# A change to a kernel

A Trainium2 kernel in Tile for eight cores. Each change is traced through the code before it is run; then its result is given, and at the end why.

## The inputs

From the reference program:

~~~python
D_MODEL = 1024
BATCH = 1
SEQ = 1024
DEPTH = 2
EPS = 1e-6
N_EVEN = (DEPTH + 1) // 2
N_ODD = DEPTH // 2
CONV_WIDTH = D_MODEL // 2
CONV_KERNEL = 31
MLSTM_HEADS = 4
MLSTM_HEAD_DIM = (D_MODEL // 2) // MLSTM_HEADS
MLSTM_WIDTH = MLSTM_HEADS * MLSTM_HEAD_DIM
MLSTM_QK_CONV = 4
MLSTM_CHUNK = 64
EVEN_IN = 2 * CONV_WIDTH + 4 * MLSTM_WIDTH + 2 * MLSTM_HEADS
GLA_HEADS = 4
GLA_KEY_DIM = (D_MODEL // 2) // GLA_HEADS
GLA_VAL_DIM = D_MODEL // GLA_HEADS
GLA_KW = GLA_HEADS * GLA_KEY_DIM
GLA_VW = GLA_HEADS * GLA_VAL_DIM
GLA_GATE_RANK = 16
GLA_TAU = 16.0
GLA_CHUNK = 64
ODD_IN = 2 * GLA_KW + 2 * GLA_VW + GLA_GATE_RANK
FFN_HIDDEN = -(-8 * D_MODEL // (3 * 256)) * 256
kernel_name = "hybrid_conv_mlstm_gla_trunk"
~~~

The reference program's inputs, by name, type and shape, before any split over the cores:

~~~text
x: bfloat16 [1, 1024, 1024]
mix_norm_g: bfloat16 [2, 1024]
ffn_norm_g: bfloat16 [2, 1024]
ffn_w1: bfloat16 [2, 1024, 2816]
ffn_w3: bfloat16 [2, 1024, 2816]
ffn_w2: bfloat16 [2, 2816, 1024]
ev_w_in: bfloat16 [1, 1024, 3080]
ev_conv_w: bfloat16 [1, 31, 512]
ev_conv_b: bfloat16 [1, 512]
ev_ln_g: bfloat16 [1, 512]
ev_ln_b: bfloat16 [1, 512]
ev_qk_conv_w: bfloat16 [1, 4, 1024]
ev_qk_conv_b: bfloat16 [1, 1024]
ev_gate_b: bfloat16 [1, 8]
ev_head_g: bfloat16 [1, 512]
ev_w_out: bfloat16 [1, 1024, 1024]
od_w_in: bfloat16 [1, 1024, 3088]
od_gate_w2: bfloat16 [1, 16, 512]
od_gate_b: bfloat16 [1, 512]
od_head_g: bfloat16 [1, 1024]
od_w_out: bfloat16 [1, 1024, 1024]
final_norm_g: bfloat16 [1024]
~~~

## The kernel

This version passes the check below. Parts that the changes do not touch are left out, as marked.

~~~python
import math
import concourse.bass as bass
from concourse import mybir
from concourse import masks
from concourse.libnrt import PhysicalAddress, logical_to_physical_core_id
from concourse.kernels.custom_comms.subchip_allgather import get_dma_mask_from_physical
F32 = mybir.dt.float32
BF = mybir.dt.bfloat16
U8 = mybir.dt.uint8
ACT = mybir.ActivationFunctionType
OP = mybir.AluOpType
AX = mybir.AxisListType
ET = mybir.EngineType
P = 128
T = 1024
D = 1024
HID = 2816
NH = HID // 128
# ... lines 19 to 34 left out
def body(tc, ins, outs):
    nc = tc.nc
    cm = [
        tc.sbuf_pool(name="const", bufs=1),
        tc.sbuf_pool(name="keep", bufs=1),
# ... lines 40 to 44 left out
    const, keep, ffw, xp, work, psp = [c.__enter__() for c in cm]
# ... lines 46 to 54 left out
    class Exchanges:
# ... lines 56 to 79 left out
        def p2p(self, sends, sources, acquire):
            recv = self.sem()
            want = set()
            for arm in tc.SwitchCoreId([ET.Pool]):
# ... lines 84 to 88 left out
                want.add(sum(bin(get_dma_mask_from_physical(phys(arm, q), phys(arm, rank))).count("1") for q in sources(rank)))
            (count,) = want
            return lambda: self.cc.wait_inc(recv, count, acquire=acquire)
        def close(self):
            self.cm.__exit__(None, None, None)
# ... lines 94 to 96 left out
    def load(out, in_):
        d = nc.sync.dma_start(out=out, in_=in_)
        if gate[0] is not None:
# ... lines 100 to 102 left out
    xt = act.tile([P, 8, D], BF, name="xt", tag="xt")
# ... lines 104 to 143 left out
    xo = keep.tile([P, D], BF, name="xo")
    load(xo[:], x[bass.ds(pid * P, P), :])
    def bcast(ap1d, n, name):
        t = keep.tile([P, n], BF, name=name)
# ... lines 148 to 154 left out
    wo1 = [keep.tile([P, 4, D], BF, name="wo1%d" % i, tag=("wo", "wob")[i]) for i in range(2)]
# ... lines 156 to 158 left out
    class Pieces:
# ... lines 160 to 183 left out
        def load_x(self, count):
            if self.t4 is None:
# ... lines 186 to 204 left out
    nc.gpsimd.tensor_tensor(out=id2[:], in0=ident[:, 0:64], in1=ident[:, 64:128], op=OP.add)
# ... lines 206 to 217 left out
    def split(hi, lo, src):
        nc.vector.tensor_copy(hi, src)
        nc.vector.tensor_tensor(out=lo, in0=src, in1=hi, op=OP.subtract)
# ... lines 221 to 242 left out
    def pair_tiles(name):
        fTo = keep.tile([P, 8, 128], BF, name="fTo" + name, tag="fTo")
        XS = keep.tile([P, 2, 512], F32, name="XS" + name, tag="XS")
        RS = keep.tile([P, 3], F32, name="RS" + name, tag="RS")
# ... lines 247 to 249 left out
    def front(i):
# ... lines 251 to 254 left out
        junk = work.tile([P, D], BF, name="junk", tag="junk", bufs=1)
        nc.scalar.activation(out=junk[:], in_=xt[:, i, :], func=ACT.Square, scale=float(D ** -0.5), accum_out=st8[:, i : i + 1])
    def rs_half(hf):
        s = slice(4 * hf, 4 * hf + 4)
        nc.gpsimd.tensor_scalar(out=rs8[:, s], in0=st8[:, s], scalar1=EPS, scalar2=None, op0=OP.add)
        pow_rs(rs8[:, s])
        split(rsh[:, s], rsl[:, s], rs8[:, s])
    def rsr_half(hf):
        s = slice(4 * hf, 4 * hf + 4)
# ... lines 264 to 268 left out
    def fold(eng, a, b):
        if eng is nc.vector:
# ... lines 271 to 281 left out
    def vog_out(i2, pv):
        s = slice(2 * i2, 2 * i2 + 2)
# ... lines 284 to 300 left out
    def conv_th(cz):
        th = act.tile([64, 512], BF, name="th", tag="th", bufs=2)
        nc.scalar.activation(out=th[:], in_=cz[64:128, :], func=ACT.Tanh, scale=0.5)
        return cz, th
    def conv_u(hf, cz, th):
        for ph in range(2):
            nc.vector.scalar_tensor_tensor(
# ... lines 308 to 311 left out
                op0=OP.add,
# ... lines 313 to 326 left out
    def qk_bias(pq):
        xb_ = act.tile([P, 512], F32, name="xq", tag="cz", bufs=2)
        nc.vector.tensor_scalar(out=xb_[:], in0=pq[:], scalar1=prm[:, 41:42], scalar2=None, op0=OP.add)
        th = act.tile([P, 512], BF, name="tq", tag="tq", bufs=2)
        nc.scalar.activation(out=th[:], in_=xb_[:], func=ACT.Tanh, scale=0.5)
        return xb_, th
    def qk_silu(hf, xb_, th):
        return nc.vector.scalar_tensor_tensor(out=qo[:, 512 * hf : 512 * hf + 512], in0=th[:], scalar=1.0, in1=xb_[:], op0=OP.add, op1=OP.mult)
    def warm(n, rhs=None):
        rhs = zeros[:] if rhs is None else rhs
# ... lines 337 to 378 left out
    nc.vector.tensor_tensor(out=gt[:], in0=gt[:], in1=gb[:].unsqueeze(1).to_broadcast([P, 8, 2]), op=OP.add)
# ... lines 380 to 386 left out
    nc.scalar.activation(out=gl_[:], in_=gabs[:], func=ACT.Exp, scale=-1.0)
    nc.scalar.activation(out=gl_[:], in_=gl_[:], func=ACT.Ln, bias=1.0)
    nc.scalar.activation(out=tog, in_=tog, func=ACT.Tanh, scale=0.5)
# ... lines 390 to 393 left out
    nc.vector.tensor_tensor_scan(out=incl[:], data0=ones[:, 0:8], data1=logf[:], initial=0.0, op0=OP.mult, op1=OP.add)
# ... lines 395 to 402 left out
    split(ach[:], acl[:], acol[:])
# ... lines 404 to 439 left out
    for hf in range(2):
        t = slice(4 * hf, 4 * hf + 4)
        nc.gpsimd.tensor_tensor(out=md[hf][:], in0=Mbv[:, t, :], in1=big[:].unsqueeze(1).to_broadcast([P, 4, P]), op=OP.add)
        nc.gpsimd.tensor_tensor(out=md[hf][:], in0=md[hf][:], in1=acol[:, t].unsqueeze(2).to_broadcast([P, 4, P]), op=OP.subtract)
    def dw_off(j, hf):
        c0, c1 = max(128 * j + 128, 512 * hf), 512 * hf + 512
        nc.scalar.activation(out=DW[:, 1024 * j + c0 : 1024 * j + c1], in_=Mb[:, c0:c1], func=ACT.Exp, scale=-1.0, bias=acol[:, j : j + 1])
    def dw_diag(hf):
        t = slice(4 * hf, 4 * hf + 4)
        nc.scalar.activation(out=DW[:].rearrange("p (j c) -> p j c", c=1152)[:, t, 0:P], in_=md[hf][:], func=ACT.Exp, scale=-1.0)
# ... lines 450 to 467 left out
    def max_sum(hf, mj):
        w = 64
        while w > 1:
            nc.gpsimd.tensor_tensor(out=mj[:, :, 0:w], in0=mj[:, :, 0:w], in1=mj[:, :, w : 2 * w], op=OP.add)
            w //= 2
        nc.gpsimd.tensor_tensor(out=em[:, 4 * hf : 4 * hf + 4].unsqueeze(2), in0=mj[:, :, 0:1], in1=mj[:, :, 1:2], op=OP.add)
# ... lines 474 to 480 left out
    nc.gpsimd.tensor_tensor(out=em[:], in0=bcum[:], in1=em[:], op=OP.add)
# ... lines 482 to 491 left out
    def conv_dw(hf, ms=range(16), pcv=None):
        pcv = pcv or ps([P, 256])
        for m in ms:
            nc.tensor.matmul(pcv[:], lhsT=wd[:, m, :, :].rearrange("p a b -> p (a b)"), rhs=ust[:, 256 * hf + m : 256 * hf + m + 256], start=(m == 0), stop=(m == 15))
        return pcv
    def conv_bias(hf, pcv):
        o = slice(256 * hf, 256 * hf + 256)
        for ph in range(2):
            c = slice(64 * ph, 64 * ph + 64)
            if hf == 0:
                nc.scalar.activation(out=cc2[:, o, ph], in_=pcv[c, :], func=ACT.Identity, bias=prm[c, 32:33])
            else:
                nc.vector.tensor_scalar(out=cc2[:, o, ph], in0=pcv[c, :], scalar1=prm[c, 32:33], scalar2=None, op0=OP.add)
# ... lines 505 to 516 left out
    SC = 0.25 * float(128 ** -0.5)
    def score(j, c0, c1, on_act):
        score_out(score_mm(j, c0, c1), on_act)
# ... lines 520 to 523 left out
    def score_out(sc, on_act):
        pS, j, c0, c1 = sc
        w = c1 - c0
        o = slice(poff[j] + c0 - 128 * j, poff[j] + c1 - 128 * j)
        d = slice(1024 * j + c0, 1024 * j + c1)
        if on_act:
            a = 4608 + 512 * (nscr[0] % 6)
            nscr[0] += 1
            nc.scalar.activation(out=PTS[:, a : a + w], in_=pS[:, 0:w], func=ACT.Copy, scale=SC)
# ... lines 533 to 537 left out
    sqh = work.tile([P, 8, 64], BF, name="sqh", tag="junk", bufs=1)
# ... lines 539 to 548 left out
    def av_out(hf):
        p = po[hf]
        s = slice(4 * hf, 4 * hf + 4)
# ... lines 552 to 559 left out
        nc.vector.scalar_tensor_tensor(out=hn[:, s, :], in0=tog[:, s, :], scalar=1.0, in1=hm[:], op0=OP.add, op1=OP.mult)
        na = 4 if hf == 0 else 2
        for ii in range(na):
            i = 4 * hf + ii
            nc.scalar.activation(out=sqh[:, i, :], in_=hn[:, i, :], func=ACT.Square, accum_out=ss1[:, i : i + 1])
# ... lines 565 to 567 left out
        for ii in range(na, 4):
            i = 4 * hf + ii
            nc.vector.scalar_tensor_tensor(out=sqh[:, i, :], in0=hn[:, i, :], scalar=1.0, in1=hn[:, i, :], op0=OP.mult, op1=OP.mult, accum_out=ss1[:, i : i + 1])
        yield
        split(payh[:, s, 64], payh[:, s, 65], ss1[:, s])
        yield
    catT = keep.tile([P, 8, 128], BF, name="catT1", tag="catT")
# ... lines 575 to 591 left out
    nc.scalar.activation(out=em[:], in_=em[:], func=ACT.Exp, scale=-1.0)
# ... lines 593 to 603 left out
    nc.scalar.activation(out=PTS[:, 7680:8192], in_=rccf, func=ACT.Identity, scale=1.0 / 512, accum_out=cst[:, 0:1])
    nc.gpsimd.tensor_scalar(out=cst[:, 1:2], in0=cst[:, 0:1], scalar1=-float(512 ** -0.5), scalar2=None, op0=OP.mult)
    nc.scalar.activation(out=PTS[:, 7680:8192], in_=rccf, func=ACT.Square, scale=float(512 ** -0.5), bias=cst[:, 1:2], accum_out=cst[:, 2:3])
# ... lines 607 to 610 left out
    nc.gpsimd.tensor_scalar(out=cst[:, 3:4], in0=cst[:, 2:3], scalar1=EPS, scalar2=None, op0=OP.add)
# ... lines 612 to 627 left out
    for r in range(4):
        nc.scalar.activation(out=catT[:, r, :], in_=pun[:, r, :], func=ACT.Silu, scale=prm[:, 43 + r : 44 + r], bias=prm[:, 47 + r : 48 + r])
    OPC = [(0, 512), (512, 768), (768, 1024)]
    def op_mm(py, catT, wo, rs, pieces=range(3)):
# ... lines 632 to 635 left out
    def resid(py, res, rs, n, xn, xb, st2):
        c = slice(512 * n, 512 * n + 512)
        for o in (xb, xn):
            if o is None:
                continue
            if rs is None:
                nc.vector.tensor_tensor(out=o[:, c], in0=py[:], in1=res[:, c], op=OP.add)
            else:
                nc.vector.scalar_tensor_tensor(out=o[:, c], in0=py[:], scalar=rs, in1=res[:, c], op0=OP.mult, op1=OP.add)
        junk = work.tile([P, D], BF, name="junk", tag="junk", bufs=1)
        nc.scalar.activation(out=junk[:, 0:512], in_=xn[:, c], func=ACT.Square, scale=float(D ** -0.5), accum_out=st2[:, n : n + 1])
    def rs_of(sa, sb):
        rs = keep.tile([P, 1], F32, name="rs1", tag="rs1", bufs=2)
        nc.vector.tensor_scalar(out=rs[:], in0=sa, scalar1=sb, scalar2=EPS, op0=OP.add, op1=OP.add)
        pow_rs(rs[:])
        return rs
    def outproj(py, mm, res, l, name):
        xn = keep.tile([P, D], F32, name="xr" + name, tag="xa")
        xb = work.tile([P, D], BF, name="xb", tag="xb")
        st2 = work.tile([P, 2], F32, name="st2", tag="st2")
        fT = keep.tile([P, 8, 128], BF, name="fT" + name, tag="fT")
        def add(j):
            a, b = OPC[j]
            nc.vector.tensor_tensor(out=xb[:, a:b], in0=py[j][:], in1=res[:, a:b], op=OP.add)
# ... lines 660 to 665 left out
        def evac(j, pt, k):
# ... lines 667 to 670 left out
            else:
                nc.scalar.activation(out=fT[:, k, :], in_=o, func=ACT.Copy, scale=g)
        mm(0)
        add(0)
        mm(1)
        add(1)
# ... lines 677 to 683 left out
        add(2)
# ... lines 685 to 692 left out
        for (a, b), p in zip(OPC, py):
            nc.vector.tensor_tensor(out=xn[:, a:b], in0=p[:], in1=res[:, a:b], op=OP.add)
# ... lines 695 to 697 left out
            junk = work.tile([P, D], BF, name="junk", tag="junk", bufs=1)
            nc.scalar.activation(out=junk[:, 0:512], in_=xn[:, a : a + 512], func=ACT.Square, scale=float(D ** -0.5), accum_out=st2[:, a // 512 : a // 512 + 1])
        return xn, fT, st2
# ... lines 701 to 704 left out
    nc.vector.tensor_reduce(out=s4[:], in_=ssv, axis=AX.XY, op=OP.add)
    nc.vector.tensor_scalar(out=s4[:], in0=s4[:], scalar1=1.0 / 128, scalar2=EPS, op0=OP.mult, op1=OP.add)
# ... lines 707 to 719 left out
    def ffn(pcs, fT, st_in, xin, pair, open_group, after, cuts, name, hook):
        exA, fTo, XS, RS = pair
        gT = keep.tile([P, 2, NC, 128], BF, name="gT" + name, tag="gT")
        wait_f = exA.p2p(lambda rank: [(rank ^ 1, fTo[:], fT[:])], lambda rank: [rank ^ 1], [fTo[:]])
        pabs = {}
        def mm(j, own):
            if own:
                pabs[j] = ps([P, 2, 2, 128])
            for wi_ in range(2):
                w = pcs.tiles[2 * (j // 2) + wi_]
                c = slice(128 * (j % 2), 128 * (j % 2) + 128)
# ... lines 731 to 745 left out
        split(hl[:, 0, 0:1], hl[:, 1, 0:1], rs[:])
# ... lines 747 to 749 left out
        exA.close()
        split(hl[:, 0, 1:2], hl[:, 1, 1:2], RS[:, 2:3])
        rr = keep.tile([P, 2, 128], F32, name="rr", tag="rr")
# ... lines 753 to 761 left out
        ex, GT = open_group()
        hook(0)
        def post(i):
            j0, j1 = GP[i]
            acq = [GT[t][:, NC * h + j0 : NC * h + j1, :] for t in range(2) for h in range(2)]
            def sends(rank):
                m = rank % 2
                o = slice(NC * m + j0, NC * m + j1)
                return [(r, GT[t][:, o, :], gT[:, t ^ m, j0:j1, :]) for r in (rank ^ 1, rank) for t in range(2)]
            return ex.p2p(sends, lambda rank: [rank, rank, rank ^ 1, rank ^ 1], acq)
# ... lines 772 to 803 left out
        xn = keep.tile([P, 2, 512], F32, name="xf" + name, tag="xb")
        xn_all.append(xn)
        pend = []
        pys = {}
        def run(t, a, b, pieces):
# ... lines 809 to 819 left out
            if 2 in pieces:
                pend.append((t, a, b, py, XS[:, t, a:b], RS[:, t : t + 1], xn[:, t, a:b], ex))
        for t in range(2):
            mine = [c for c in cuts if c[0] == t]
            for phase in ([(0, 1), (2,)] if t == 0 else [(0, 1, 2)]):
                for c in mine:
                    run(*c, phase)
        after(*pend.pop())
        return xn
# ... lines 829 to 842 left out
    def halves(t, B):
        return t.rearrange("p (b two c) -> p b two c", two=2, c=B)
    def consts2():
        gp.tensor_copy(Wk[:, 0, :], tri[:])
        gp.tensor_tensor(out=Wk[:, 1, :], in0=ones[:], in1=tri[:], op=OP.subtract)
        for n_, B in ((2, 64), (3, 32)):
            blockdiag(B)
            gp.tensor_copy(halves(Wk[:, n_, :], B)[:, :, 0, :], halves(lb[:], B)[:, :, 0, :])
            gp.tensor_copy(halves(Wk[:, n_, :], B)[:, :, 1, :], halves(tb[:], B)[:, :, 1, :])
        gp.tensor_copy(bm[:], tb[:])
        blockdiag(16)
        gp.tensor_scalar(out=halves(Wb[:], 16)[:, :, 0, :], in0=halves(lb[:], 16)[:, :, 0, :], scalar1=-1.0, scalar2=None, op0=OP.mult)
        gp.tensor_copy(halves(Wb[:], 16)[:, :, 1, :], halves(tb[:], 16)[:, :, 1, :])
# ... lines 856 to 859 left out
    fb = tc.sbuf_pool(name="ffb", bufs=1, reuse_waits="tile")
    ffb = fb.__enter__()
    def load_b(pcs, n):
        while len(pcs.tiles) < len(pcs.src) and n:
            pcs.load(ffb, 1, "b%d" % len(pcs.tiles))
            n -= 1
    def tiles_GT(name):
        return [ffb.tile([P, NH, 128], BF, name="GT%s%d" % (name, t)) for t in range(2)]
    w2v_ = ins["od_w_in"][0].rearrange("(k p) n -> p k n", p=P)
    w2 = keep.tile([P, 8, 384], BF, name="w2")
    wgl = keep.tile([P, 4, 16], BF, name="wgl")
# ... lines 871 to 895 left out
    wo2 = [keep.tile([P, 4, D], BF, name="wo2%d" % i, tag=("wo", "wob")[i]) for i in range(2)]
    wov = ins["od_w_out"][0].rearrange("(r p) n -> p r n", p=P)
    nT = [keep.tile([P, 512], BF, name="nT%d" % n) for n in range(2)]
    nR = keep.tile([P, 2, 18], BF, name="nR")
    hR = hp.tile([P, 8, 2, 18], BF, name="hR")
    xres = keep.tile([P, 2, 512], F32, name="xres")
# ... lines 902 to 907 left out
    st2f = keep.tile([P, 3], F32, name="st2f")
# ... lines 909 to 912 left out
    def gather(t, a, b, py, xin, rs, xn, ex):
# ... lines 914 to 916 left out
        nc.vector.scalar_tensor_tensor(out=xb[:, a:b], in0=py[:], scalar=rs, in1=xin, op0=OP.mult, op1=OP.add)
# ... lines 918 to 923 left out
        gate[0] = ex.send(h2[t][:, :, a:b], nT[t][:, a:b], **AG)
        nc.vector.scalar_tensor_tensor(out=xn, in0=py[:], scalar=rs, in1=xin, op0=OP.mult, op1=OP.add)
        junk = work.tile([P, D], BF, name="junk", tag="junk", bufs=1)
        c = CUT0.index((t, a, b))
        nc.scalar.activation(out=junk[:, 0 : b - a], in_=xn, func=ACT.Square, scale=float(D ** -0.5), accum_out=st2f[:, c : c + 1])
        if b == 512 and t == 1:
# ... lines 930 to 935 left out
            nc.vector.tensor_tensor(out=st2f[:, 1:2], in0=st2f[:, 1:2], in1=st2f[:, 2:3], op=OP.add)
# ... lines 937 to 939 left out
            gate[0] = ex.send(hR[:].rearrange("p r t c -> p r (t c)"), nR[:].rearrange("p t c -> p (t c)"), **AG)
            xa = xn_all[0]
            ex.p2p(lambda rank: [(rank - rank % 2 + q, xres[:, rank % 2, :], xa[:, q, :]) for q in range(2)], lambda rank: [rank, rank ^ 1], [xres[:]])()
            ex.close()
    def open0():
        GT = tiles_GT("0")
# ... lines 946 to 991 left out
    def z_out(pv, r):
        t = slice(r, r + 3, 2)
# ... lines 994 to 1000 left out
    def logits(hf):
# ... lines 1002 to 1007 left out
        nc.scalar.activation(out=ab[:], in_=ab[:], func=ACT.Exp, scale=-1.0)
# ... lines 1009 to 1013 left out
    def gate_exp(hf):
        t = slice(4 * hf, 4 * hf + 4)
        ers[hf] = act.tile([P, 4, 128], F32, name="er", tag="f32", bufs=3)
        nc.scalar.activation(out=ers[hf][:], in_=zt[:, t, 128:256], func=ACT.Exp, scale=-1.0)
    def gate_sig(hf):
        er = ers[hf]
        nc.scalar.activation(out=er[:], in_=er[:], func=ACT.Ln, bias=1.0)
        nc.scalar.activation(out=er[:], in_=er[:], func=ACT.Exp, scale=-1.0)
    def gate_mul(hf):
        t = slice(4 * hf, 4 * hf + 4)
# ... lines 1024 to 1038 left out
    def kinds(hf):
        for i in range(4 * hf, 4 * hf + 4):
            pe = ps([P, 4, 128])
            nc.tensor.matmul(pe[:], lhsT=la[:, i, :], rhs=Wk[:], start=True, stop=True)
            nc.scalar.activation(out=EX[:, i, :, :], in_=pe[:], func=ACT.Exp, scale=IT)
# ... lines 1044 to 1051 left out
    def base(hf, clb):
        s = slice(4 * hf, 4 * hf + 4)
        for e, sc in ((eb[1], -IT), (eb[0], IT)):
            nc.scalar.activation(out=e[:, s, :], in_=clb[:], func=ACT.Exp, scale=sc)
    def mul(out, a, b, eng=nc.vector):
        eng.tensor_tensor(out=out, in0=a, in1=b, op=OP.mult)
    def mul_kb(hf):
        t = slice(4 * hf, 4 * hf + 4)
        mul(kb[:, t, :], k3[:, t, :], EX[:, t, 1, :])
    def mul_qb(hf):
        t = slice(4 * hf, 4 * hf + 4)
        mul(qb[:, t, :], q3[:, t, :], EX[:, t, 0, :], nc.gpsimd)
    def mul_k(hf):
        t = slice(4 * hf, 4 * hf + 4)
# ... lines 1066 to 1069 left out
    def mul_q(hf, eng):
        t = slice(4 * hf, 4 * hf + 4)
# ... lines 1072 to 1075 left out
    def dec_out(hf):
        t = slice(4 * hf, 4 * hf + 4)
        nc.vector.tensor_copy(dec[:, t].unsqueeze(2), EX[:, t, 0, 127:128])
    def mul_bk(hf):
        t = slice(4 * hf, 4 * hf + 4)
        mul(bk[:, t, :], k3[:, t, :], eb[1][:, t, :])
    def mul_bq(hf, eng):
        t = slice(4 * hf, 4 * hf + 4)
# ... lines 1084 to 1106 left out
    def near_out(hf, pB):
        s = slice(4 * hf, 4 * hf + 4)
# ... lines 1109 to 1115 left out
    def states(hf, pkv):
        for ii in range(4 if hf == 0 else 3):
            i = 4 * hf + ii
            Sn = act.tile([P, 128], F32, name="S", tag="S", bufs=3)
            if Sf[0] is None:
                nc.vector.tensor_copy(Sn[:], pkv[:, ii, :])
            else:
                nc.vector.scalar_tensor_tensor(out=Sn[:], in0=Sf[0][:], scalar=dec[:, i : i + 1], in1=pkv[:, ii, :], op0=OP.mult, op1=OP.add)
# ... lines 1124 to 1136 left out
    def o_out(hf, pos):
        t = slice(4 * hf, 4 * hf + 4)
        sq2 = act.tile([P, 4, 128], BF, name="sq2", tag="sq2")
        def square(ii):
            i = 4 * hf + ii
            nc.scalar.activation(out=sq2[:, ii, :], in_=pos[ii // 2][:, ii % 2, :], func=ACT.Square, accum_out=ss2[:, i : i + 1])
# ... lines 1143 to 1151 left out
        split(pay2[:, t, 128], pay2[:, t, 129], ss2[:, t])
    A, B = range(4), range(4, 8)
# ... lines 1154 to 1157 left out
    nc.vector.tensor_reduce(out=ssg[:].rearrange("p (q t) -> p q t", t=2), in_=hv[:, :, :, :, 0:2], axis=AX.XY, op=OP.add)
    nc.scalar.activation(out=rsg[:], in_=ssg[:], func=ACT.Ln, bias=eps_t[:])
    nc.scalar.activation(out=rsg[:], in_=rsg[:], func=ACT.Exp, scale=-0.5)
    for t in range(2):
        nc.vector.tensor_tensor(out=glr[:, t::2, :], in0=hv[:, :, t, 0, 2:18], in1=hv[:, :, t, 1, 2:18], op=OP.add)
    nc.vector.tensor_tensor(out=glb[:], in0=glr[:], in1=rsg[:].unsqueeze(2).to_broadcast([P, 8, 16]), op=OP.mult)
    gl_t(0)
    split(rsh2[:], rsl2[:], rsg[:])
# ... lines 1166 to 1184 left out
    z_out(pv02, 0)
    pe1 = kinds(1)
    mul_kb(0)
    mul_k(0)
    dec_out(0)
    mul_qb(0)
    mul_q(0, nc.gpsimd)
    clb1 = base_clip(pe1)
    ktrans(0)
    mul_bk(0)
    mul_bq(0, nc.vector)
    pv13 = z_mm(1)
    base(1, clb1)
    mul_kb(1)
    mul_qb(1)
    mul_q(1, nc.gpsimd)
    mul_k(1)
    dec_out(1)
    z_out(pv46, 4)
    ktrans(1)
    pA0 = far_mm(0)
    pB0 = near_mm(0)
    far_out(0, pA0)
    z_out(pv13, 1)
    pv57 = z_mm(5, None, (0,))
    pkv0 = kv_mm(0)
    z_mm(5, pv57, (1,))
    gate_exp(0)
    st = states(0, pkv0)
    next(st)
    mul_bk(1)
    next(st)
    mul_bq(1, nc.vector)
    next(st)
    next(st)
    gate_sig(0)
    gate_mul(0)
    pA1 = far_mm(1)
    pB1 = near_mm(1)
    z_out(pv57, 5)
    far_out(1, pA1)
    pkv1 = kv_mm(1)
    near_out(0, pB0)
    gate_exp(1)
    st = states(1, pkv1)
    next(st)
    near_out(1, pB1)
    next(st)
    next(st)
    gate_sig(1)
    gate_mul(1)
    po0 = o_mm(0)
    o_out(0, po0)
    po1 = o_mm(1)
    warm(10)
    o_out(1, po1)
    gate[0] = ex3.send(rc2[:], pay2[:], **A2A)
    ff1.load_x(1)
    r4 = act.tile([P, 4], F32, name="r4")
    ssv = rc2[:].rearrange("p (h a) o -> p h a o", a=2)[:, :, :, 128:130]
    nc.vector.tensor_reduce(out=r4[:], in_=ssv, axis=AX.XY, op=OP.add)
    nc.scalar.activation(out=r4[:], in_=r4[:], func=ACT.Ln, scale=1.0 / (256 * 128), bias=eps_t[:])
    nc.scalar.activation(out=r4[:], in_=r4[:], func=ACT.Exp, scale=-0.5, bias=lnb[:])
    cat2 = act.tile([P, 8, 128], BF, name="cat2", tag="la")
    for h in range(4):
        nc.vector.tensor_scalar(out=cat2[:, 2 * h : 2 * h + 2, :], in0=rc2[:, 2 * h : 2 * h + 2, 0:128], scalar1=r4[:, h : h + 1], scalar2=None, op0=OP.mult)
    warm(5, rc2[:, 0:3, :].rearrange("p a b -> p (a b)"))
    catT2 = keep.tile([P, 8, 128], BF, name="catT2", tag="catT")
    pts = []
    for b in range(2):
        pt = ps([P, 4, 128], BF)
        for rr in range(4):
            nc.tensor.transpose(pt[:, rr, :], cat2[:, 4 * b + rr, :], ident[:])
        pts.append(pt)
    for b in range(2):
        g = prm[:, 56 + 4 * b : 60 + 4 * b].unsqueeze(2).to_broadcast([P, 4, 128])
        nc.vector.tensor_tensor(out=catT2[:, 4 * b : 4 * b + 4, :], in0=pts[b][:], in1=g, op=OP.mult)
    py2 = [ps([P, b - a]) for a, b in OPC]
    x3, fT1, sty = outproj(py2, lambda j: op_mm(py2, catT2, wo2, range(8), [j]), xres[:].rearrange("p a b -> p (a b)"), 1, "2")
    m2.__exit__(None, None, None)
# ... lines 1265 to 1275 stand in the diff
        recv = ex.cc.sems[3 + t]
        for arm in tc.SwitchCoreId([ET.Pool]):
            rank = arm.logical % 8
            pa = PhysicalAddress.from_phys(phys(arm, 0), node_id=arm.node_id_4)
            mask = get_dma_mask_from_physical(arm.pa.phys, pa.phys)
            if rank:
                ex.cc.remote_dma(f[:, rank // 2, rank % 2, a:b], fo[t][:, a:b], remote_sem=recv, pid=pa.pnc, routing_id=pa.rid, dma_engine_mask=mask)
# ... lines 1283 to 1327 stand in the diff
    def open1():
        GT = tiles_GT("1")
        for f in fall2:
            nc.gpsimd.memset(f[:], 0.0)
        return Exchanges([GT[0][:], GT[1][:], fall2[0][:], fall2[1][:]], 5), GT
    ffn(ff1, fT1, sty, x3, (ex3, *pair1), open1, final, CUT1, "1", hook1)
    fb.__exit__(None, None, None)
    for c in reversed(cm):
        c.__exit__(None, None, None)
~~~

## The check

Each version is built for the chip and then run in the instruction-level simulator with its race detector on. The run must end, and the outputs must be finite and agree with the reference within bounds. A version can fail by a data race, a semaphore race, a deadlock, NaN or inf, wrong values, a read of memory that it has not written, or a refusal by the build. The simulator fills memory that was never written with NaN and refuses most reads of bytes that still belong to an earlier tile. Tile gives a tile its slot at its first write; tiles of one tag take their slots in the order in which the code first writes them, while other ready work may be reordered; a deadlock over slots is found when the kernel is built.

## Change 1, to the kernel above

~~~diff
--- before.py
+++ after.py
@@ -1265,11 +1265,11 @@
     hpc.__exit__(None, None, None)
     fb = tc.sbuf_pool(name="ffb1", bufs=1, reuse_waits="tile")
     ffb = fb.__enter__()
-    fall2 = [ffb.tile([P, 4, 2, 514], BF, name="fall%d" % t) for t in range(2)]
+    fall2 = [ffb.tile([P, 4, 2, 518], BF, name="fall%d" % t) for t in range(2)]
     fo = [f[:, 0, 0, :] for f in fall2]
     fscaled = [ffb.tile([P, 4, D], BF, name="fs%d" % t) for t in range(2)]
+    rf = keep.tile([P, 2, 4], F32, name="rf")
     st3 = keep.tile([P, 2, 3], F32, name="st3")
-    rf = keep.tile([P, 2, 4], F32, name="rf")
     ov = outs[0][0].rearrange("(q t p) c -> p q t c", p=P, t=2)
     def tail(t, ex, a, b, waits):
         f = fall2[t]
@@ -1283,45 +1283,52 @@
             if rank == 0 and waits:
                 count = sum(bin(get_dma_mask_from_physical(phys(arm, r_), phys(arm, 0))).count("1") for r_ in range(1, 8))
                 ex.cc.wait_inc(recv, waits * count, acquire=[f[:]])
-    CUT1 = [(0, 0, 256), (0, 256, 512), (1, 0, 192), (1, 192, 384), (1, 384, 512)]
+    CUT1 = [(0, 0, 256), (0, 256, 512), (1, 0, 192), (1, 192, 432), (1, 432, 512)]
     def final(t, a, b, py, xin, rs, xn, ex):
         nc.vector.scalar_tensor_tensor(out=xn, in0=py[:], scalar=rs, in1=xin, op0=OP.mult, op1=OP.add)
         nc.vector.tensor_tensor(out=fo[t][:, a:b], in0=xn, in1=gfin[:, a:b], op=OP.mult)
         junk = work.tile([P, D], BF, name="junk", tag="junk", bufs=1)
         mine = [c[1] for c in CUT1 if c[0] == t]
         j = mine.index(a)
-        nc.scalar.activation(out=junk[:, 0 : b - a], in_=xn, func=ACT.Square, scale=float(D ** -0.5), accum_out=st3[:, t, j : j + 1])
+        n = len(mine)
+        ss = st3[:, t, j : j + 1]
+        if t == 1 and b == 512:
+            nc.vector.scalar_tensor_tensor(out=junk[:, 0 : b - a], in0=xn, scalar=1.0 / D, in1=xn, op0=OP.mult, op1=OP.mult, accum_out=ss)
+        else:
+            nc.scalar.activation(out=junk[:, 0 : b - a], in_=xn, func=ACT.Square, scale=float(D ** -0.5), accum_out=ss)
         if b < 512:
             tail(t, ex, a, b, 0)
-            if t == 1 and j == 1:
-                scale(0, (0,), 4)
+            if t == 1:
+                scale(0, (0,), 0, (j,))
             return
-        nc.vector.tensor_reduce(out=st3[:, t, 0:1], in_=st3[:, t, 0 : len(mine)], axis=AX.X, op=OP.add)
-        split(fo[t][:, 512:513], fo[t][:, 513:514], st3[:, t, 0:1])
-        tail(t, ex, a, 514, len(mine))
-        if t == 1:
-            ex.close()
-        if t == 1:
-            scale(0, (1,), 4)
-            scale(0, (2, 3), 4)
-        factors(t)
-        if t == 1:
-            scale(1, (0,), 1)
-            scale(1, (1,), 2)
-            scale(1, (2, 3), 3)
+        split(fo[t][:, 512 : 512 + n], fo[t][:, 512 + n : 512 + 2 * n], st3[:, t, 0:n])
+        tail(t, ex, a, 512 + 2 * n, n)
+        if t == 0:
+            factors(0)
+            return
+        ex.close()
+        scale(0, (1,), 4)
+        scale(0, (2, 3), 4)
+        factors(1)
+        scale(1, (0,), 1, (0, 1))
+        scale(1, (1,), 2)
+        scale(1, (2, 3), 3)
     def factors(t):
-        nc.vector.tensor_reduce(out=rf[:, t, :], in_=fall2[t][:, :, :, 512:514], axis=AX.XY, op=OP.add)
+        nc.vector.tensor_reduce(out=rf[:, t, :], in_=fall2[t][:, :, :, 512 : 512 + 2 * len([c for c in CUT1 if c[0] == t])], axis=AX.XY, op=OP.add)
         nc.scalar.activation(out=rf[:, t, :], in_=rf[:, t, :], func=ACT.Ln, bias=eps_t[:])
         nc.scalar.activation(out=rf[:, t, :], in_=rf[:, t, :], func=ACT.Exp, scale=-0.5)
-    def scale(t, qs, on_act):
-        for q in qs:
-            i = fall2[t][:, q, :, 0:512]
-            o = fscaled[t][:, q, :].rearrange("p (m c) -> p m c", m=2)
-            if q < on_act:
-                nc.vector.tensor_scalar(out=o, in0=i, scalar1=rf[:, t, q : q + 1], scalar2=None, op0=OP.mult)
-            else:
-                nc.scalar.activation(out=o, in_=i, func=ACT.Copy, scale=rf[:, t, q : q + 1])
-        nc.sync.dma_start(out=ov[:, qs[0] : qs[-1] + 1, t, :], in_=fscaled[t][:, qs[0] : qs[-1] + 1, :])
+    def scale(t, qs, on_act, halves=(None,)):
+        for m in halves:
+            ms = slice(0, 2) if m is None else slice(m, m + 1)
+            for q in qs:
+                i = fall2[t][:, q, ms, 0:512]
+                o = fscaled[t][:, q, :].rearrange("p (m c) -> p m c", m=2)[:, ms, :]
+                if q < on_act:
+                    nc.vector.tensor_scalar(out=o, in0=i, scalar1=rf[:, t, q : q + 1], scalar2=None, op0=OP.mult)
+                else:
+                    nc.scalar.activation(out=o, in_=i, func=ACT.Copy, scale=rf[:, t, q : q + 1])
+            c = slice(0, D) if m is None else slice(512 * m, 512 * m + 512)
+            nc.sync.dma_start(out=ov[:, qs[0] : qs[-1] + 1, t, c], in_=fscaled[t][:, qs[0] : qs[-1] + 1, c])
     def hook1(i):
         if i == 3:
             nc.scalar.preload_act_table_set("natural_log_exp_and_others")
~~~

### Trace

1. The hunks, in diff order.
 - `fall2` grows from 514 to 518 columns, and `fo` stays its `[:, 0, 0, :]` view.
 - `rf` is declared before `st3`, with unchanged shapes.
 - `CUT1` for t=1 becomes 0-192, 192-432, 432-512.
 - `final`: the last t=1 square goes to VectorE with `accum_out=ss`. The early `scale` of t=0, q=0 goes to ScalarE in two halves. The reduce of `st3` disappears, and `split` writes 2n columns from 512. `tail` sends up to 512+2n.
 - `factors` reduces 2n columns.
 - `scale` gains `halves` and a column slice `c` in the output DMA.

2. Width of the statistics columns. For t=0, `mine` has 2 entries, so n=2. `split(fo[t][:, 512 : 512 + n], fo[t][:, 512 + n : 512 + 2 * n], st3[:, t, 0:n])` writes 512:514 and 514:516. For t=1, n=3, so it writes 512:515 and 515:518. The tile ends at 518, so the last access is in bounds. The three operands of each `split` call are [P,2] or [P,3], which match. `st3` is [P,2,3], and `0:3` fits.

3. Who writes each `st3` column before `split`? For t=0, j=0 and j=1 are written by the ScalarE `accum_out=ss`. For t=1, j=0 and j=1 are written by ScalarE and j=2 (b=512) by VectorE. All n columns have a writer under the same tile name, so Tile orders `split` after them. Is the third column on the same scale? ScalarE computes (x·D^-0.5)², and VectorE computes (x·1/D)·x. Both are x²/1024, summed along the piece.

4. Is the new VectorE operation legal? `xn` is fp32 in SBUF and serves as both inputs, so both start in the same quadrant. The output is the bf16 `junk[:, 0:80]`, and the accumulator is an fp32 [P,1]. The same operand shape stands in `av_out`, with `out=sqh[...]` bf16 and `accum_out=ss1[...]`. The SBUF-to-SBUF form has no PSUM input. `junk` has one slot, so this write follows the release of the earlier `junk`, whose only accessor is a ScalarE square that needs nothing from here. No cycle arises from it.

5. Arrival on rank 0. Each sender with rank 1 to 7 calls `remote_dma(f[:, rank // 2, rank % 2, a:b], fo[t][:, a:b], ...)` once per piece. For t=0 the pieces are 0:256 and 256:516. For t=1 they are 0:192, 192:432 and 432:518. These are contiguous and disjoint, and together they cover the data and the statistics. Rank 0 calls `wait_inc(recv, waits * count, acquire=[f[:]])` with waits n = 2 and 3, equal to the number of sends per sender. `recv = ex.cc.sems[3 + t]` differs per t, so increments of t=1 cannot satisfy the wait of t=0. The three t=1 sends share one semaphore, but only their full sum is awaited, so no partial value is trusted.

6. What does `factors` read? For t=0 it is `fall2[0][:, :, :, 512:516]`, shape [P,4,2,4], reduced over XY to [P,4]. Slot (0,0) is local to rank 0 and the other seven come from ranks 1 to 7; all are acquired before the reduce. For t=1 it reads 512:518. On other ranks the rest of `fall2` holds zeros from `nc.gpsimd.memset(f[:], 0.0)`, which covers the new columns, and Ln has `bias=eps_t[:]`, so no NaN arises there. The sum over hi, lo and pieces equals the former total up to rounding: each hi/lo pair carries a piece sum, where formerly one pair carried the total. The output `rf` is fp32.

7. The early `scale`. At t=1, j=0 the call is `scale(0, (0,), 0, (0,))`, and at j=1 it is `scale(0, (0,), 0, (1,))`. First trip: m=0, ms=0:1, q=0, i=`fall2[0][:, 0, 0:1, 0:512]` of [P,1,512], o of [P,1,512]. Since 0<0 is false, ScalarE Copy runs with a [P,1] fp32 scale, a form used before for q=3. Is `rf[:, 0, :]` ready? `factors(0)` was called in the last t=0 trip, after `tail` with its wait, so the writer precedes in code and the tile dependency holds. The second trip writes o for m=1, columns 512:1024. The DMA sources are `fscaled[0][:, 0:1, 0:512]` and then `512:1024`, each written by the copy just before it.

8. Could ScalarE now block something that the wait needs? The Copy at j=0 waits for `rf` of t=0, hence for all ranks' t=0 pieces. Rank 0 sends nothing in `tail`. Other ranks' t=0 results need the GT exchange. A t=0 product on rank 0 itself takes the whole hidden dimension before `final` runs, and its pair partner needs rank 0's `gT`, whose posts precede that. Also, `factors(0)` already put a VectorE reduce and two ScalarE activations behind the same wait. The new Copy adds a waiter behind an existing one, so no ring closes.

9. Coverage of the output. For t=0: q=0 halves 0 and 1, then (1,) and (2,3) with limit 4 on VectorE. For t=1: q=0 in halves with limit 1 on VectorE, (1,) with limit 2 on VectorE, then (2,3) with limit 3, so q=2 on VectorE and q=3 on ScalarE. Every q, t and column is written once. The DRAM slice `ov[:, 0:1, t, c]` is [P,1,512] against a source of [P,1,512]; with m=None, `c` is 0:1024. The parameter `halves` shadows the outer function only inside `scale`, which does not call it.

10. New cut widths. 240 and 80 columns are below 512 fp32, so each product fits one PSUM bank. Starts 192 and 432 in bf16 are at bytes 384 and 864, and a 518-column row is 1036 bytes, so element alignment holds. The body of `run` is left out; the `cuts` argument is generic and previously took widths 256, 192 and 128. The row growth is 64 bytes per `fall2` tile, 128 bytes in all.

11. Overlap on senders: rank r's DMA reads `fo[1][:, 0:192]` while VectorE writes 192:432, which is disjoint, and `scale` on that rank only reads `fall2`. `ex.close()` keeps its place after the last `tail`. The reordered `rf`/`st3` declarations only change names in order, as slots come at first write.

12. Weighing: no access lacks a writer, and no count disagrees with its sends. The riskiest new access is the read of 512:518 in `factors(1)`; it is closed by `tail(t, ex, a, 512 + 2 * n, n)`, which sends those columns and waits for three rounds. What remains is the unprinted `run`. The forecast is that the version passes.

Verdict before the run: it passes the check (chance of passing: 90 in 100).

### Result

The version passed the check.

## Why change 1 passed

A near version produced NaN or inf:

~~~text
concourse.bass_interp.WorkerFailure: Worker process crashed during simulation: 3 (exit code 1), 4 (exit code 1), 5 (exit code 1), 8 (exit code 1)
Worker 3 raised bass_rust.NonfiniteError: fall0_14387 has 2 nan elements, 0.006009615384615385%
(The other workers' errors are in this exception's `raised`, and on stderr.)
~~~

From that version to this one:

~~~diff
--- before.py
+++ after.py
@@ -1270,4 +1270,5 @@
     fscaled = [ffb.tile([P, 4, D], BF, name="fs%d" % t) for t in range(2)]
     rf = keep.tile([P, 2, 4], F32, name="rf")
+    st3 = keep.tile([P, 2, 3], F32, name="st3")
     ov = outs[0][0].rearrange("(q t p) c -> p q t c", p=P, t=2)
     def tail(t, ex, a, b, waits):
@@ -1290,5 +1291,6 @@
         mine = [c[1] for c in CUT1 if c[0] == t]
         j = mine.index(a)
-        ss = fo[t][:, 512 + 2 * j : 514 + 2 * j].bitcast(F32)
+        n = len(mine)
+        ss = st3[:, t, j : j + 1]
         if t == 1 and b == 512:
             nc.vector.scalar_tensor_tensor(out=junk[:, 0 : b - a], in0=xn, scalar=1.0 / D, in1=xn, op0=OP.mult, op1=OP.mult, accum_out=ss)
@@ -1297,9 +1299,11 @@
         if b < 512:
             tail(t, ex, a, b, 0)
+            if t == 1:
+                scale(0, (0,), 0, (j,))
             return
-        tail(t, ex, a, 512 + 2 * len(mine), len(mine))
+        split(fo[t][:, 512 : 512 + n], fo[t][:, 512 + n : 512 + 2 * n], st3[:, t, 0:n])
+        tail(t, ex, a, 512 + 2 * n, n)
         if t == 0:
             factors(0)
-            scale(0, (0,), 0)
             return
         ex.close()
@@ -1311,5 +1315,5 @@
         scale(1, (2, 3), 3)
     def factors(t):
-        nc.vector.tensor_reduce(out=rf[:, t, :], in_=fall2[t][:, :, :, 512 : 512 + 2 * len([c for c in CUT1 if c[0] == t])].bitcast(F32), axis=AX.XY, op=OP.add)
+        nc.vector.tensor_reduce(out=rf[:, t, :], in_=fall2[t][:, :, :, 512 : 512 + 2 * len([c for c in CUT1 if c[0] == t])], axis=AX.XY, op=OP.add)
         nc.scalar.activation(out=rf[:, t, :], in_=rf[:, t, :], func=ACT.Ln, bias=eps_t[:])
         nc.scalar.activation(out=rf[:, t, :], in_=rf[:, t, :], func=ACT.Exp, scale=-0.5)
~~~

The easiest place to break is the column carrying per-piece sums: `fall2` is a bf16 tile, while the sums are fp32. In this version they are accumulated in `ss = st3[:, t, j : j + 1]`, an F32 tile, and crossed over by `split(fo[t][:, 512 : 512 + n], fo[t][:, 512 + n : 512 + 2 * n], st3[:, t, 0:n])`. That writes a bf16 copy and a bf16 remainder, both finite for a finite sum that does not round past the largest bf16 value. `factors` then adds them as bf16 values.

The near version wrote raw fp32 into the bf16 columns: `fo[t][:, 512 + 2 * j : 514 + 2 * j].bitcast(F32)`. The low half of an fp32 number is arbitrary bits, and read as bf16 it may have an all-ones exponent.

The message fits: 2 elements at 0.006009615 % means 33280 elements, which is 128 × 260, the t=0 slice 256:516 that `tail` sends. The 2 NaN elements are such low halves, by exclusion. The line that writes the data columns is the same in both versions, and the passing run shows finite data and finite sums, so neither the data nor a high half is NaN. A column never written is excluded too: `nc.gpsimd.memset(f[:], 0.0)` fills the whole of each `fall2` tile. The message names the tile, not the instruction.

The deciding rule comes from the message: its count of 260 columns shows that the simulator tested the slice as bf16, the type in which `tail` addresses it, and not as the fp32 of the bitcast views. On a chip a plain copy would move those bytes unchanged (not run). The arrival counts also hold: n sends per rank meet `waits * count`.

The trace in hindsight. The forecast was right. Steps 2, 5 and 6 decided it: the `split` columns 512 to 516 and 512 to 518 fit, are sent, and are awaited before the reduce. Step 6 names the hi/lo pairs but does not say why they must be bf16 values rather than fp32 bits, which is what the near run shows. Step 8 rests on left-out lines for the claim that the product "takes the whole hidden dimension before `final` runs"; steps 7 and 10 rest on the unprinted parts of `ffn` for call order and for `run`. The pass settles these for the simulator: no deadlock followed, and widths 240 and 80 were accepted.

To carry over. When fp32 statistics travel in spare columns of a bf16 tile, check whether they are converted to bf16 parts or bitcast, since the simulator tests the moved elements for NaN in the type in which they are moved, here the tile's own.
